# A change to a kernel

A Trainium2 kernel in raw Bass. Each change is traced through the code before it is run; then its result is given, and at the end why.

## The inputs

From the reference program:

~~~python
D_MODEL = 1024
BATCH = 1
SEQ = 256
DEPTH = 2
CTX_LEN = 256
GRID_W = 64
MLA_HEADS = 8
QK_NOPE_DIM = 64
QK_ROPE_DIM = 32
QK_HEAD_DIM = QK_NOPE_DIM + QK_ROPE_DIM
V_HEAD_DIM = 64
Q_LORA_RANK = 256
KV_LORA_RANK = 128
MLA_OUT = MLA_HEADS * V_HEAD_DIM
CONV_DIM = 512
CONV_K = 3
IN_SPLITS = [Q_LORA_RANK,
             Q_LORA_RANK + KV_LORA_RANK,
             Q_LORA_RANK + KV_LORA_RANK + QK_ROPE_DIM,
             Q_LORA_RANK + KV_LORA_RANK + QK_ROPE_DIM + CONV_DIM,
             Q_LORA_RANK + KV_LORA_RANK + QK_ROPE_DIM + 2 * CONV_DIM]
D_IN = Q_LORA_RANK + KV_LORA_RANK + QK_ROPE_DIM + 3 * CONV_DIM
KV_COL_START = Q_LORA_RANK
KV_COL_END = Q_LORA_RANK + KV_LORA_RANK + QK_ROPE_DIM
MIX_WIDTH = MLA_OUT + CONV_DIM
D_FF = 2816
N_MOD = 9
ROPE_BASE = 10000.0
EPS = 1e-6
Q_BLOCK = 128
ATTN_SCALE = 1.0 / math.sqrt(QK_HEAD_DIM)
DEPTH_2 = 1
D_MIX = D_MODEL
ML_HEADS = 4
ML_HEAD_DIM = 128
ML_WIDTH = ML_HEADS * ML_HEAD_DIM
HG_HEADS = 4
CONV_W = 3
def setup_inputs(seed=0):
    out = dict(first_inputs(seed))
    for name, value in second_inputs(seed + 1).items():
        if name != "x":
            out[name + "_2"] = value
    return out
def setup_inputs(seed=0):
    import zlib
    import numpy as np
    out = dict(_drawn_inputs(seed))
    spreads = {}
    factors = {'ctx': 3.245,
     'b_ada': 3.037,
     'q_norm_w': 8.0,
     'kv_norm_w': 8.0,
     'norm1_w_2': 2.976,
     'mlstm_norm_w_2': 14.704,
     'hgrn_lb_logits_2': 8.0,
     'hgrn_norm_w_2': 3.113,
     'norm2_w_2': 6.541}
    for name, (base, spread) in spreads.items():
        noise = np.random.default_rng([zlib.crc32(name.encode()), seed]).standard_normal(out[name].shape)
        drawn = base * np.exp(spread * noise) if base else spread * noise
        out[name] = __import__('jax').numpy.asarray(drawn.astype(out[name].dtype))
    for name, factor in factors.items():
        out[name] = (out[name] * factor).astype(out[name].dtype)
    return out
~~~

## The kernel

This version passes the check below. Parts that the changes do not touch are left out, as marked.

~~~python
from contextlib import ExitStack
import numpy as np
import concourse.bass as bass
from concourse import mybir
F32 = mybir.dt.float32
F32R = mybir.dt.float32r
U32 = mybir.dt.uint32
ACT = mybir.ActivationFunctionType
ALU = mybir.AluOpType
AX_X = mybir.AxisListType.X
P = 128
D = 1024
KC = D // P
CTX, LAT = 256, 256
T = CTX + LAT
# ... lines 16 to 24 left out
ROWS = LAT // GRID
EPS = 1e-6
SCALE = QK ** -0.5
# ... lines 28 to 32 left out
MH = 4
MSCALE = P ** -0.5
# ... lines 35 to 49 left out
EARLY_CONSTS = 3 * P + 32 + 2 * LAT + 1
CONSTS, N_CONSTS = _columns(
    [("ident", P), ("ones", P), ("sum_rows", 32), ("perm", P), ("cos", LAT), ("sin", LAT), ("eps", 1),
# ... lines 53 to 117 left out
PROJECTIONS = {
    "ml_q": lambda w, hg: 0, "ml_k": lambda w, hg: w, "hg_zf": lambda w, hg: hg + w, "hg_zb": lambda w, hg: hg + 2 * w,
    "hg_q": lambda w, hg: hg, "ml_v": lambda w, hg: 2 * w, "hg_v": lambda w, hg: hg + 3 * w,
    "ml_o": lambda w, hg: 3 * w, "hg_g": lambda w, hg: hg + 4 * w}
def build_program(nc, stream, columns_in, cond_in, x_in, ctx2_in, params_in, consts_in, out, until=None):
    with ExitStack() as stack:
# ... lines 124 to 146 left out
        with ExitStack() as shared:
            h_hi = shared.enter_context(nc.sbuf_tensor("h_hi", [P, KC, T], F32R))
# ... lines 149 to 153 left out
        bank = [stack.enter_context(nc.psum_tensor(f"bank{b}", [P, 512], F32)) for b in range(8)]
        sems = {}
        def sem(name):
            if name not in sems:
                sems[name] = stack.enter_context(nc.semaphore(name))
            return sems[name]
# ... lines 160 to 240 left out
        class Chain:
            def __init__(self, engine, name):
                self.engine, self.sem, self.n = engine, sem(name), 0
            def mark(self, instruction):
                self.n += 1
                instruction.then_inc(self.sem, 1)
                return self.n
            def wait(self, n):
                self.engine.wait_ge(self.sem, n)
            def link(self, instruction):
                self.wait(self.mark(instruction))
# ... lines 252 to 271 left out
        g_gate = arena[:, 22:24, :].rearrange("p a (b t) -> p (a b) t", b=2)
        q_hg = arena[:, 24:26, :].rearrange("p a (b t) -> p (a b) t", b=2)
        k_hg = [arena[:, 26:30, :], arena[:, 30:34, :]]
        decay = [arena[:, 34:38, :], arena[:, 12:16, :]]
        hg_scores = arena[:, 0:4, :].rearrange("p h (c t) -> p h c t", c=2)
        hg_ctx_scores = arena[:, 4:6, :]
        hg_rows = arena[:, 24:26, :].rearrange("p a (b c v) -> p (a b) c v", b=2, c=2)
        hg_out = arena[:, 16:18, :].rearrange("p a (b t) -> p (a b) t", b=2)
        hg_sums = small[:, 56:64]
        N_FACTORS = 4
        hg_factor = [[h[:, 4 * e + 2 * part:4 * e + 2 * part + 2, :].rearrange("p a (b t) -> p (a b) t", b=2)
                      for part in range(2)] for e in range(N_FACTORS)]
        hg_factors = [h[:, 4 * e:4 * e + 4, :] for e in range(N_FACTORS)]
        ml_decay = [arena[:, 26 + 2 * e:28 + 2 * e, :].rearrange("p a (b t) -> p (a b) t", b=2) for e in range(2)]
        ml_weight = [arena[:, 30 + 2 * e:32 + 2 * e, :].rearrange("p a (b t) -> p (a b) t", b=2) for e in range(2)]
        ml_rows = arena[:, 12:14, :].rearrange("p a (b c v) -> p (a b) c v", b=2, c=2)
        ml_out = arena[:, 14:16, :].rearrange("p a (b t) -> p (a b) t", b=2)
        ml_sums = small[:, 76:84]
        ml_rec = small[:, 64:68].rearrange("p (d b) -> p d b", d=2)
        ml_den = small[:, 68:72].rearrange("p (d b) -> p d b", d=2)
        ml_floor = small[:, 40:56].rearrange("p (d b h) -> p d b h", d=2, b=2)
        junk = [squares[:, n // 4, n % 4 * P:(n % 4 + 1) * P] for n in range(2 * MH)]
        gate_tmp = [arena[:, 2 + j, :] for j in range(3)]
        u_rows = [scaled[0:MH, 0, :], squares[0:MH, 2, :]]
        m_rows = [x[0:MH, 0, 0:CTX], x[0:MH, 1, 0:CTX]]
        floor_rows = [x[0:MH, 2, 0:CTX], x[0:MH, 3, 0:CTX]]
        u_cols = small[:, 0:2 * 4 * MH]
        bounds = small[:, 40:56].rearrange("p (k d c) -> p k d c", k=2, d=2)
        HALVES_B = [(name, c) for name in PROJECTIONS for c in range(4)]
        LOG_STEPS = (16, 17, 18, 19)
        V_HALVES = [n for n, (name, _) in enumerate(HALVES_B) if name.endswith("_v")]
        WIDE = ("ml_k", "hg_zf", "hg_zb", "ml_v", "hg_v")
        HG_STAGES = ["ctx0", "ctx1"] + list(range(LEVELS + 1)) + ["diagonal"]
        N_TAPS = 2 * 8
        raw_b = [[arena[:, 2 * e + part, 0:LAT] for part in range(2)] for e in range(3)]
        acc_b = [[arena[:, 6 + 2 * e + part, 0:LAT] for part in range(2)] for e in range(3)]
        product_b = [arena[:, 12 + e, 0:LAT] for e in range(3)]
        def later(n):
            return not (isinstance(n, int) and n == 0)
        def spread(j, rows):
            return const("ident", j, 1, rows=rows).broadcast_to([rows, P])
        def lat_valid(direction, c):
            if direction == 0:
                return c * P, LAT
            return 0, (c + 1) * P
        def taps(rows, cols):
            for dy in (-1, 0, 1):
                for dx in (-1, 0, 1):
                    if (dy or dx) and abs(dy) < rows:
                        r = slice(max(0, -dy), rows - max(0, dy)), slice(max(0, dy), rows - max(0, -dy))
                        c = slice(max(0, -dx), cols - max(0, dx)), slice(max(0, dx), cols - max(0, -dx))
                        yield 3 * (dy + 1) + dx + 1, (r[0], c[0]), (r[1], c[1])
        def modulation(name, kc, which):
            if name in ("norm_a", "norm_b"):
                mod, j = mods[2], ("norm_a", "norm_b").index(name)
            else:
# ... lines 328 to 365 left out
        def _(pe):
# ... lines 367 to 581 left out
            def mla_and_conv(i):
# ... lines 583 to 585 left out
                def exchange(r):
# ... lines 587 to 591 left out
                    width = LAT if r == 0 else 2 * LAT
# ... lines 593 to 626 left out
                for n in range(20):
# ... lines 628 to 635 left out
                    if n >= 16:
                        c = n - 16
                        for q in range(2):
                            last = nc.tensor.matmul(acc[:, q * LAT:(q + 1) * LAT], latent[:, 2, c * P:(c + 1) * P],
# ... lines 640 to 694 left out
            def projections():
# ... lines 696 to 699 left out
                gate, first = joint_product([bank[6][:, :], bank[0][:, 0:LAT]], [normed(0), normed(CTX)], await_chunk, 2)
# ... lines 701 to 722 left out
            def hgrn():
                for n, stage in enumerate(HG_STAGES):
# ... lines 725 to 728 left out
                    if stage in ("ctx0", "ctx1"):
                        if n == 0:
                            pe.wait_ge(sem("projected"), len(HALVES_B))
                        for hd in range(MH):
                            for c in range(2):
                                last = nc.tensor.matmul(bank[hd][:, c * LAT:(c + 1) * LAT], k[:, hd, c * P:(c + 1) * P], q[:, hd, :],
# ... lines 735 to 747 left out
                for hd in range(MH):
                    pe.wait_ge(sem("hg_ctx_moved"), hd + 1)
                    for b in range(2):
                        for c in range(4):
                            w = hg_ctx_scores[:, hd % 2, c * LAT + b * P:c * LAT + (b + 1) * P] if c < 2 else \
                                hg_scores[:, hd, c - 2, b * P:(b + 1) * P]
                            last = nc.tensor.matmul(bank[4 + hd][:, b * P:(b + 1) * P], w, v_hg[:, c, hd * P:(hd + 1) * P], start=c == 0,
                                                    stop=c == 3, skip_group_check=True)
                            if hd == b == c == 0:
                                last.then_inc(half_begun, 1)
                    last.then_inc(sem("hg_out_sum"), 1)
            def mlstm():
                pe.wait_ge(sem("late_consts"), 16)
                pe.wait_ge(sem("gate_rows"), 1)
                pe.wait_ge(sem("hg_ctx_moved"), MH)
                for d in range(2):
                    for c in range(4):
                        at = MH * (4 * d + c)
                        last = nc.tensor.matmul(bank[2][:, at:at + MH], u_rows[d][:, c * P:(c + 1) * P], const("ident", 0, MH, rows=MH),
                                                start=True, stop=True)
                    for b in range(2):
                        at = 2 * 4 * MH + MH * (2 * d + b)
                        last = nc.tensor.matmul(bank[2][:, at:at + MH], floor_rows[d][:, b * P:(b + 1) * P], const("ident", 0, MH, rows=MH),
                                                start=True, stop=True)
                last.then_inc(sem("u_turned"), 1)
                pe.wait_ge(sem("u_cols"), 1)
                pe.wait_ge(sem("conv_silu"), 2)
                def maxima(n):
                    hd, d = n // 2, n % 2
                    if n >= 2:
                        pe.wait_ge(sem("ml_decayed"), n - 1)
                    nc.tensor.matmul(bank[2 + d][:, 0:LAT], spread(hd, MH), m_rows[d], start=True, stop=True)\
                        .then_inc(sem("ml_max"), 1)
                def scores(hd):
                    if hd:
                        pe.wait_ge(sem("ml_weighted"), 2 * hd)
                    for c in range(4):
                        last = nc.tensor.matmul(bank[c // 2][:, c % 2 * LAT:(c % 2 + 1) * LAT], k_ml[:, hd, c * P:(c + 1) * P],
                                                q_ml[:, hd, :], start=c % 2 == 0, stop=c % 2 == 1, skip_group_check=True)
                    last.then_inc(sem("ml_score"), 1)
                maxima(0)
                maxima(1)
                scores(0)
                pe.wait_ge(sem("hg_out_moved"), 2 * MH)
                for hd in range(MH):
                    for b in range(2):
                        last = nc.tensor.transpose(bank[6 + hd // 2][:, hd % 2 * LAT + b * P:hd % 2 * LAT + (b + 1) * P],
                                                   hg_rows[:, hd, b, :], ident)
# ... lines 796 to 804 stand in the diff
                        pe.wait_ge(sem(f"ml_moved{d}"), hd)
                    for b in range(2):
                        chunks = [c for c in range(4) if c < 2 or lat_valid(d, c - 2)[0] <= b * P < lat_valid(d, c - 2)[1]]
                        for c in chunks:
                            last = nc.tensor.matmul(bank[4 + d][:, b * V1:(b + 1) * V1], ml_weight[d][:, c, b * P:(b + 1) * P],
                                                    v_ml[:, c, hd, :], start=c == 0, stop=c == chunks[-1], skip_group_check=True)
                    last.then_inc(sem("ml_num_sum"), 1)
                pe.wait_ge(sem("hg_gated"), MH)
                for hd in range(MH):
                    for b in range(2):
                        pe.wait_ge(sem(f"ml_scaled{b}"), hd + 1)
                        last = nc.tensor.transpose(bank[TURNED_BANK[hd]][:, b * P:(b + 1) * P], ml_rows[:, hd, b, :], ident)
                    last.then_inc(sem("ml_turned"), 1)
            def conv_ffn():
                def pair(p):
                    j, at = p % PAIRS, AT["up", p]
                    pe.wait_ge(sem("up_moved"), p + 1)
                    full_wait(pe, at)
                    for gv in range(2):
                        for kc in range(KC):
                            if gv == 0 and p == 0:
                                pe.wait_ge(sem("h_ready"), h_before("norm_b") + kc + 1)
                            last = nc.tensor.matmul(bank[PAIR_BANKS[j][gv]][:, 0:LAT], raw[at % RING][:, kc, gv * P:(gv + 1) * P],
                                                    h[:, kc, CTX:], start=kc == 0, stop=kc == KC - 1)
                            if gv == kc == 0:
                                last.then_inc(unit_begun, 1)
                    last.then_inc(sem("up_sum"), 1)
# ... lines 832 to 859 left out
        def _(act):
# ... lines 861 to 886 left out
            def raw_high(name, kc):
# ... lines 888 to 891 left out
                for which, a, b in halves(name):
                    nc.scalar.activation(areas[RAW_AREA[name]][0](kc)[:, a:b], x[:, kc, a:b], ACT.Copy, scale=scales[:, kc, which:which + 1])\
                        .then_inc(sem("raw_high"), 1)
            def delayed_norm(name, first, second, third):
# ... lines 896 to 903 left out
                nc.scalar.activation(norm_rms[:, 0:(T - t0) // P], sum_bank(name)[:, 0:(T - t0) // P], ACT.Sqrt, bias=const("eps"),
                                     scale=1.0 / D).then_inc(sem("rms_ready"), 1)
# ... lines 906 to 925 left out
            def modulate(name, kc):
                hi = areas[OPERAND_AREA[name]][0]
                t0 = START[name]
                if t0 == 0 and kc < KC:
                    act.wait_ge(sem("h_scaled"), h_before(name) + kc + 1)
                    s, b = modulation(name, kc, 1)
                    own.mark(nc.scalar.activation(scaled[:, kc % N_SCALED, 0:CTX], scaled[:, kc % N_SCALED, 0:CTX], ACT.Identity, bias=b, scale=s))
# ... lines 933 to 936 left out
            def norm(name, squared=0, then=None):
# ... lines 938 to 942 left out
                nc.scalar.activation(norm_rms[:, 0:(T - t0) // P], bank[SUM_BANK][:, 0:(T - t0) // P], ACT.Sqrt, bias=const("eps"),
                                     scale=1.0 / D).then_inc(sem("rms_ready"), 1)
# ... lines 945 to 948 left out
                for kc in range(KC + 1):
                    if t0 == 0 and kc < KC:
                        act.wait_ge(sem("h_scaled"), h_before(name) + kc + 1)
                        s, b = modulation(name, kc, 1)
                        own.mark(nc.scalar.activation(squares[:, kc % 4, 0:CTX], squares[:, kc % 4, 0:CTX], ACT.Identity, bias=b, scale=s))
# ... lines 954 to 958 left out
            def swiglu(name, norm_name, norm_after):
# ... lines 960 to 963 left out
                def delayed_silu(p=0):
                    act.wait_ge(sem("gate_scaled"), RAW_UNITS * DELAYED_FFN.index(norm_name) + p + 1)
                    for which, a, b in halves(norm_name):
                        last = nc.scalar.activation(squares[:, p, a:b], squares[:, p, a:b], ACT.Silu, bias=delayed_bias[p][0][which])
                        own.mark(last) if which else None
                    own.wait(own.n)
                    last.then_inc(sem("silu_ready"), 1)
                def high(p, j):
                    act.wait_ge(sem("pair_moved"), p + (UP * f + 4))
                    nc.scalar.activation(hidden_parts(name, p)[0][:, t0:], squares[:, j, t0:], ACT.Copy).then_inc(sem("hidden_high"), 1)
# ... lines 974 to 977 left out
                for p in range(1, UP):
                    at = AT[f"up{name}", p]
                    if p == 1 and norm_name in DELAYED:
                        delayed_silu(0)
                        high(0, 0)
# ... lines 983 to 994 left out
                    high(p - 1, (p - 1) % PAIRS)
                last = (UP - 1, (UP - 1) % PAIRS)
                down(name, norm_after, lambda: silu(*last), lambda: high(*last), then=THEN.get(norm_after))
# ... lines 998 to 1021 left out
            def mla_and_conv(i):
                tag, t0 = f"mix{i}", CTX if i == DEPTH - 1 else 0
                delayed_norm(f"norm2{i}", *(AT[f"in{i}", j] for j in range(3)))
                for n in range(16):
# ... lines 1026 to 1037 left out
                    if n == 9:
                        for j, width in ((0, QR), (1, KVR)):
                            first = t0 if j == 0 else 0
                            act.wait_ge(sem(f"latent_norm_sum{tag}"), j + 1)
                            nc.scalar.activation(latent_rms[:, j, first:], bank[j][:, 0:T - first], ACT.Sqrt, bias=const("eps"),
                                                 scale=1.0 / width).then_inc(sem(f"latent_rms{tag}"), 1)
# ... lines 1044 to 1056 left out
                for n in range(len(units) + 2):
# ... lines 1058 to 1061 left out
                    if n < len(units):
# ... lines 1063 to 1066 left out
                        nc.scalar.activation(probs[:, n % 3, 0:keys], bank[SCORE_BANKS[n % 3]][:, 0:keys], ACT.Exp,
                                             bias=small[:, n % 4:n % 4 + 1], scale=SCALE,
# ... lines 1069 to 1078 left out
            def gate_rows():
                act.wait_ge(sem("gate_abs"), 1)
                own.link(nc.scalar.activation(gate_tmp[0], gate_tmp[0], ACT.Exp, scale=-1.0))
                nc.scalar.activation(gate_tmp[0], gate_tmp[0], ACT.Ln, bias=const("ones", 0, 1)).then_inc(sem("gate_log"), 1)
            def move(n):
# ... lines 1084 to 1086 left out
                if name == "ml_q":
                    last = nc.scalar.activation(q_raw[:, c, :], acc[:, 0:LAT], ACT.Copy)
                elif name == "ml_k":
                    last = nc.scalar.activation(k_raw[:, c, :], acc[:, :], ACT.Copy)
                elif name in ("hg_zf", "hg_zb"):
                    d = int(name == "hg_zb")
                    own.mark(nc.scalar.activation(decay[d][:, c, :], acc[:, :], ACT.Sigmoid))
                    last = nc.scalar.activation(k_hg[d][:, c, :], acc[:, :], ACT.Sigmoid, scale=-1.0)
                elif name == "hg_q":
                    last = nc.scalar.activation(q_hg[:, c, :], acc[:, 0:LAT], ACT.Silu)
# ... lines 1097 to 1101 left out
                elif name == "ml_o":
                    last = nc.scalar.activation(o_gate[:, c, :], acc[:, 0:LAT], ACT.Sigmoid)
                else:
                    last = nc.scalar.activation(g_gate[:, c, :], acc[:, 0:LAT], ACT.Silu)
                last.then_inc(sem("projected"), 1)
            def projections():
                act.wait_ge(sem("bound_logits"), 1)
                for k in range(2):
                    own.link(nc.scalar.activation(bounds[:, k, :, :], small[:, 56:64].rearrange("p (d c) -> p d c", d=2), ACT.Sigmoid,
                                                  scale=-1.0 if k else 1.0))
                nc.scalar.activation(small[:, 33:34], bounds[:, 0, 0, 0:1], ACT.Copy).then_inc(sem("bounds"), 1)
                for n in range(len(HALVES_B) + 2):
# ... lines 1114 to 1117 left out
                    if n - 2 in V_HALVES:
                        m = V_HALVES.index(n - 2)
                        act.wait_ge(sem("value_turned"), m + 1)
                        target, scale = (v_ml[:, :, m, 0:P], 1.0) if m < 4 else (v_hg[:, :, m % 4 * P:(m % 4 + 1) * P], MSCALE)
                        nc.scalar.activation(target, bank[4][:, :].rearrange("p (c f) -> p c f", c=4), ACT.Copy, scale=scale)\
# ... lines 1123 to 1125 left out
                    if n in LOG_STEPS:
                        own.wait(own.n)
                        d, pair = divmod(LOG_STEPS.index(n), 2)
                        for cc in (2 * pair, 2 * pair + 1):
                            nc.scalar.activation(decay[d][:, cc, :], decay[d][:, cc, :], ACT.Ln, bias=bounds[:, 0, d, cc:cc + 1],
                                                 scale=bounds[:, 1, d, cc:cc + 1]).then_inc(sem("log_decay"), 1)
            def hgrn():
                for n, stage in enumerate(HG_STAGES):
                    q, k = hg_factor[n % N_FACTORS]
                    if stage in ("ctx0", "ctx1"):
# ... lines 1136 to 1138 left out
                        own.mark(nc.scalar.activation(q, decay[d][:, :, CTX:], ACT.Exp))
                        for hd in range(MH):
                            total = decay[d][:, hd, CTX - 1:CTX] if d == 0 else decay[d][:, hd, 0:1]
                            last = nc.scalar.activation(k[:, hd, :], decay[d][:, hd, 0:CTX], ACT.Exp, bias=total, scale=-1.0)
                            own.mark(last) if hd < MH - 1 else None
                        own.wait(own.n)
                        last.then_inc(sem("hg_exp"), 1)
                    elif stage != "diagonal":
                        act.wait_ge(sem("hg_differences"), n - 1)
                        nc.scalar.activation(hg_factors[n % N_FACTORS], hg_factors[n % N_FACTORS], ACT.Exp).then_inc(sem("hg_exp"), 1)
                for what, count in ((q_ml, 4), (k_ml, 8)):
                    act.wait_ge(sem("qk_conv"), count)
                    nc.scalar.activation(what, what, ACT.Silu).then_inc(sem("conv_silu"), 1)
                for hd in range(MH):
                    act.wait_ge(sem("hg_product"), 2)
                    if hd >= 2:
                        act.wait_ge(sem("hg_out_sum"), hd - 1)
                    nc.scalar.activation(hg_ctx_scores[:, hd % 2, :], bank[hd][:, :], ACT.Copy).then_inc(sem("hg_ctx_moved"), 1)
                    if hd >= 2:
                        convert(AT["out", 0], hd - 2)
                nc.scalar.activation(small[:, 72:73], const("eps"), ACT.Sqrt)
                for hd in range(MH):
                    act.wait_ge(sem("hg_out_sum"), hd + 1)
                    for b in range(2):
                        own.mark(nc.scalar.activation(junk[2 * hd + b], bank[4 + hd][:, b * P:(b + 1) * P], ACT.Square,
                                                      accum_out=hg_sums[:, 2 * hd + b:2 * hd + b + 1]))
                own.wait(own.n)
                nc.scalar.activation(hg_sums, hg_sums, ACT.Sqrt, bias=const("eps"), scale=1.0 / P).then_inc(sem("hg_rms"), 1)
# ... lines 1167 to 1179 stand in the diff
                        if c == 0:
# ... lines 1181 to 1190 stand in the diff
                nc.scalar.activation(ml_sums, ml_sums, ACT.Sqrt, bias=const("eps"), scale=1.0 / P).then_inc(sem("ml_rms"), 1)
                act.wait_ge(sem("ml_rinv"), 1)
                for hd in range(MH):
                    nc.scalar.activation(ml_rows[:, hd, 0, :], ml_rows[:, hd, 0, :], ACT.Copy, scale=ml_sums[:, 2 * hd:2 * hd + 1])\
                        .then_inc(sem("ml_scaled0"), 1)
                for hd in range(MH):
                    high("ml", hd)
                out_product("out", "norm_b")
            def num_out(n):
                hd, d = n // 2, n % 2
                if d == 0:
                    act.wait_ge(sem("ml_rec"), n + 1)
                    for b in range(2):
                        last = nc.scalar.activation(ml_rows[:, hd, b, :], bank[4][:, b * V1:b * V1 + P], ACT.Copy, scale=ml_rec[:, 0, b:b + 1])
                        if b == 0:
                            own.mark(last)
                    own.wait(own.n)
                    last.then_inc(sem("ml_moved0"), 1)
                else:
                    act.wait_ge(sem("ml_moved1"), hd + 1)
                    for b in range(2):
                        own.mark(nc.scalar.activation(junk[2 * hd + b], ml_rows[:, hd, b, :], ACT.Square,
                                                      accum_out=ml_sums[:, 2 * hd + b:2 * hd + b + 1]))
            def high(part, hd):
                act.wait_ge(sem(f"{part}_gated"), hd + 1)
                source, chunk = (hg_out, hd) if part == "hg" else (ml_out, MH + hd)
                nc.scalar.activation(h_hi[:, chunk, CTX:], source[:, hd, :], ACT.Copy).then_inc(sem("out_high"), 1)
            def conv_ffn():
                def move(p, j, first=False):
# ... lines 1220 to 1222 left out
                    for part in range(2):
                        source = bank[PAIR_BANKS[j][part]][:, 0:LAT]
                        nc.scalar.activation(raw_b[j][part], source, ACT.Copy)
                        centre = param("ffn_conv", 4 * 2 * FC + part * FC + p, 1)
                        last = nc.scalar.activation(acc_b[j][part], source, ACT.Copy, scale=centre)
# ... lines 1228 to 1231 left out
                def high(p, j):
                    act.wait_ge(sem("product_b"), p + 4)
                    nc.scalar.activation(hidden_hi[:, p, CTX:], product_b[j], ACT.Copy).then_inc(sem("hidden_high"), 1)
# ... lines 1235 to 1239 left out
                for p in range(UP - 3):
                    high(p, p % PAIRS)
# ... lines 1242 to 1245 left out
                high(UP - 3, (UP - 3) % PAIRS)
                last = (UP - 1, (UP - 1) % PAIRS)
                down("", "final2", lambda: gate(*last), lambda: high(UP - 2, (UP - 2) % PAIRS), lambda: high(*last))
# ... lines 1249 to 1273 left out
        def _(dve):
# ... lines 1275 to 1277 left out
            def convert(at, sub, chunks=KC):
                buffer = At.half % 2
                dve.wait_ge(half_high, At.half + 1)
                nc.vector.tensor_tensor(w_lo[:, buffer, 0:chunks, :], raw[at % RING][:, 0:chunks, sub * P:(sub + 1) * P],
                                        w_hi[:, buffer, 0:chunks, :].bitcast(F32), ALU.subtract).then_inc(half_ready, 1)
                At.half += 1
            def side(b):
# ... lines 1285 to 1288 left out
                bias = param("b_ada0", 2 * j, 2 * n).rearrange("p (n q) -> p n q", q=2).unsqueeze(3).broadcast_to([P, n, 2, 2])
                nc.vector.tensor_tensor(mods[0][:, 2 * j:2 * (j + n), :].rearrange("p (n q) c -> p n q c", q=2),
                                        turned, bias, ALU.add).then_inc(sem("side_done"), 1)
# ... lines 1292 to 1297 left out
            def column(n):
# ... lines 1299 to 1301 left out
                bias = param("b_mod" if name == "mod" else f"b_{name}", j, 1)
                for c in range(conditions(COLUMNS[n])):
# ... lines 1304 to 1306 left out
                    nc.vector.tensor_tensor_reduce(column_products[at % 2], columns_raw[n % COLUMN_RING][:, :], cond_rows[:, c, :], 1.0, bias,
                                                   ALU.mult, ALU.add, mods[list(SIDES).index(name)][:, j, c:c + 1])\
# ... lines 1309 to 1315 left out
            def factors(which, j, weight):
                shift = KC * 3 * j
                modulated_by(which, shift, 2 * KC)
                own.link(nc.vector.scalar_tensor_tensor(scales[:, :, :], mods[which][:, shift + KC:shift + 2 * KC, :], 1.0,
                                                        param(*weight).unsqueeze(2).broadcast_to([P, KC, 2]), ALU.add, ALU.mult))
# ... lines 1321 to 1331 left out
            def raw_low(name, kc):
                for k, (which, a, b) in enumerate(halves(name)):
                    hi, lo = (part(kc)[:, a:b] for part in areas[RAW_AREA[name]])
                    dve.wait_ge(sem("raw_high"), raw_parts(name, kc) + k + 1)
                    nc.vector.scalar_tensor_tensor(lo, x[:, kc, a:b], scales[:, kc, which:which + 1], hi.bitcast(F32), ALU.mult, ALU.subtract)\
                        .then_inc(sem("raw_ready"), 1)
            def add_square(name, kc):
# ... lines 1339 to 1341 left out
                nc.vector.tensor_tensor(square_sum[:, t0:], square_sum[:, t0:], squares[:, kc % 4, t0:], ALU.add).then_inc(sem("square_added"), 1)
            def delayed_norm(name, first, second, third):
# ... lines 1344 to 1361 left out
                for kc in range(KC + 2):
# ... lines 1363 to 1367 left out
                    if 1 <= kc <= KC:
# ... lines 1369 to 1371 left out
                        nc.vector.tensor_scalar(target, target, s, b, ALU.mult, ALU.add).then_inc(sem("h_lat_ready"), 1)
                    if kc >= 2:
                        c = kc - 2
                        dve.wait_ge(sem("h_high"), before + c + 1)
                        nc.vector.tensor_tensor(lo(c)[:, t0:], scaled[:, c % N_SCALED, t0:], hi(c)[:, t0:].bitcast(F32), ALU.subtract)\
# ... lines 1377 to 1386 left out
            def norm(name, then=None):
# ... lines 1388 to 1406 left out
                for kc in range(KC + 2):
# ... lines 1408 to 1412 left out
                    if 1 <= kc <= KC:
# ... lines 1414 to 1416 left out
                        nc.vector.tensor_scalar(target, target, s, b, ALU.mult, ALU.add)\
                            .then_inc(sem("h_lat_ready" if split else "h_ready"), 1)
                    if split and kc >= 2:
# ... lines 1420 to 1423 left out
                        nc.vector.tensor_tensor(lo(c)[:, t0:], squares[:, c % 4, t0:], hi(c)[:, t0:].bitcast(F32), ALU.subtract)\
                            .then_inc(sem("h_ready"), 1)
            def swiglu(name, norm_name):
# ... lines 1427 to 1436 left out
                def delayed_product(p=0):
                    dve.wait_ge(sem("bias_moved"), DELAYED.index(norm_name) + 1)
                    dve.wait_ge(sem("silu_ready"), UP * f + p + 1)
                    for which, a, b in halves(norm_name):
                        last = nc.vector.scalar_tensor_tensor(squares[:, p, a:b], squares[:, 3, a:b], delayed_bias[p][1][which],
                                                              squares[:, p, a:b], ALU.add, ALU.mult)
                        own.mark(last) if which else None
                    own.wait(own.n)
                    last.then_inc(sem("pair_moved"), 1)
                def rest(p, j):
                    dve.wait_ge(sem("hidden_high"), p + (UP * f + 1))
                    hi, lo = hidden_parts(name, p)
                    nc.vector.tensor_tensor(lo[:, t0:], squares[:, j, t0:], hi[:, t0:].bitcast(F32), ALU.subtract)\
# ... lines 1450 to 1476 left out
            def update_chunk(name, kc, t0):
                dve.wait_ge(sem("acc_ready"), KC * BANKED.index(name) + kc + 1)
                acc = bank[OUT_BANK[kc]]
                for start, which in ((0, 1), (CTX, 0)):
                    if start >= t0:
                        last = nc.vector.scalar_tensor_tensor(x[:, kc, start:start + CTX], acc[:, start - t0:start - t0 + CTX],
                                                              gates[:, kc, which:which + 1], x[:, kc, start:start + CTX],
                                                              ALU.mult, ALU.add)
# ... lines 1485 to 1528 left out
            def mla_and_conv(i):
                tag, t0 = f"mix{i}", CTX if i == DEPTH - 1 else 0
                def delayed_latents(u=0):
                    dve.wait_ge(sem(f"latent_sum{tag}"), 2 * u + 2)
                    for sub in range(2):
# ... lines 1534 to 1537 left out
                        for which, a, b in (((1, 0, CTX),) if first == 0 else ()) + ((0, CTX, T),):
                            last = nc.vector.tensor_scalar(target[:, a:b], target[:, a:b], delayed_bias[u][sub][which], None, ALU.add)
                            own.mark(last) if which else None
# ... lines 1541 to 1550 left out
                def rope(r):
# ... lines 1552 to 1555 left out
                    cos = const("cos")[R].unsqueeze(1).broadcast_to([ROPE, n, LAT])
                    sin = const("sin")[R].unsqueeze(1).broadcast_to([ROPE, n, LAT])
                    turned = rope_tmp[R, 0:n * LAT].rearrange("p (n t) -> p n t", n=n)
                    own.mark(nc.vector.tensor_tensor(turned, bank[ROPE_BANK[r]][R, 0:n * LAT].rearrange("p (n t) -> p n t", n=n), sin, ALU.mult))
                    own.link(nc.vector.tensor_tensor(f, f, cos, ALU.mult))
                    nc.vector.tensor_tensor(f, f, turned, ALU.add).then_inc(sem(f"roped{tag}"), 1)
# ... lines 1562 to 1589 left out
                for n in range(len(units) + 3):
# ... lines 1591 to 1605 left out
                    if 0 <= m < len(units) and m % 2:
# ... lines 1607 to 1609 left out
                        high = h_hi[:, hd // 2, tc * P:(tc + 1) * P]
                        own.link(nc.vector.tensor_copy(high, out_))
                        nc.vector.tensor_tensor(h_lo[:, hd // 2, tc * P:(tc + 1) * P], out_, high.bitcast(F32),
                                                ALU.subtract).then_inc(sem(f"attended{tag}"), 1)
                    if n in CONV_STEPS[i]:
                        c = CONV_STEPS[i].index(n)
                        dve.wait_ge(sem(f"conv_high{tag}"), c + 1)
                        nc.vector.tensor_tensor(h_lo[:, 4 + c, t0:], squares[:, c, t0:], h_hi[:, 4 + c, t0:].bitcast(F32), ALU.subtract)\
                            .then_inc(sem(f"conv_out{tag}"), 1)
            def bounds_of_decay():
                logits = param("lb").rearrange("p (d l c) -> p d l c", d=2, l=2)
                nc.vector.tensor_tensor(small[:, 56:64].rearrange("p (d c) -> p d c", d=2), logits[:, :, 0, :], logits[:, :, 1, :],
                                        ALU.subtract).then_inc(sem("bound_logits"), 1)
# ... lines 1623 to 1625 left out
            def gate_rows(part):
# ... lines 1627 to 1629 left out
                maxima = [rms[0:MH, :], rinv[0:MH, :]]
# ... lines 1631 to 1633 left out
                elif part == 1:
                    dve.wait_ge(sem("gate_log"), 1)
                    own.link(nc.vector.scalar_tensor_tensor(log_f, g, 0.0, log_f, ALU.min, ALU.subtract))
                elif part == 2:
                    own.mark(nc.vector.tensor_copy(sums[0], log_f[32:32 + MH, :]))
                    own.mark(nc.vector.tensor_copy(segments(sums[1], False), segments(log_f[96:96 + MH, :], True)))
                    own.link(nc.vector.tensor_copy(segments(u_back, False), segments(g[64:64 + MH, :], True)))
                elif part == 3:
                    for d in range(2):
                        own.link(nc.vector.tensor_tensor_scan(sums[d], sums[d], sums[d], 0.0, ALU.add, ALU.bypass))
                elif part == 4:
                    own.mark(nc.vector.tensor_tensor(u_rows[0], g[0:MH, :], sums[0], ALU.subtract))
                    own.link(nc.vector.tensor_tensor(u_back, u_back, sums[1], ALU.subtract))
                elif part == 5:
                    for d, u in enumerate((u_rows[0], u_back)):
                        own.link(nc.vector.tensor_tensor_scan(maxima[d], u, u, 0.0, ALU.max, ALU.bypass))
                elif part == 6:
                    for d in range(2):
                        own.link(nc.vector.scalar_tensor_tensor(sums[d][:, CTX:], maxima[d][:, CTX:], -1.0, sums[d][:, CTX:],
                                                                ALU.mult, ALU.subtract))
                else:
                    own.mark(nc.vector.tensor_copy(segments(u_rows[1], False), segments(u_back, True)))
                    for a, rows in ((maxima, m_rows), (sums, floor_rows)):
                        own.mark(nc.vector.tensor_copy(rows[0], a[0][:, CTX:]))
                        own.mark(nc.vector.tensor_copy(rows[1], a[1][:, CTX:][:, ::-1]))
                    own.wait(own.n)
                    nc.vector.memset(small[:, 39:40], 0.0).then_inc(sem("gate_rows"), 1)
            def qk_conv(group, c):
# ... lines 1662 to 1664 left out
                for source, target, rows, cols in windows:
                    source, target = (a.rearrange("p (r c) -> p r c", c=cols) for a in (source, target))
                    own.link(nc.vector.tensor_scalar(target, source, param("qk_conv", KC * 4 + 4 * group + c, 1), None, ALU.mult))
                    for tap, (ro, co), (ri, ci) in taps(rows, cols):
                        to = target[:, ro, co]
                        own.link(nc.vector.scalar_tensor_tensor(to, source[:, ri, ci], param("qk_conv", KC * tap + 4 * group + c, 1), to,
                                                                ALU.mult, ALU.add))
                dve.sem_inc(sem("qk_conv"), 1)
            def decay_sums(d, c):
                dve.wait_ge(sem("bounds"), 1)
                dve.wait_ge(sem("projected"), 16)
                own.mark(nc.vector.tensor_scalar(k_hg[d][:, c, :], k_hg[d][:, c, :], bounds[:, 1, d, c:c + 1], None, ALU.mult))
                dve.wait_ge(sem("log_decay"), 4 * d + c + 1)
                for s in range(2):
                    part = decay[d][:, c, s * CTX:(s + 1) * CTX]
                    part = part[:, ::-1] if d else part
                    nc.vector.tensor_tensor_scan(part, part, part, 0.0, ALU.add, ALU.bypass).then_inc(sem("decay_summed"), 1)
            def projections():
                own.link(nc.vector.memset(v_ml[:, :, :, P:V1], 1.0))
                dve.wait_ge(sem("gate_sum"), 1)
                own.link(nc.vector.tensor_scalar(squares[:, 3, :], bank[6][:, :], param("gate_b"), None, ALU.add))
# ... lines 1686 to 1695 left out
            def hgrn():
# ... lines 1697 to 1702 left out
                def differences(n):
# ... lines 1704 to 1711 left out
                    shape = [P, MH, LAT // (2 * size), size]
# ... lines 1713 to 1715 left out
                    for out_, a, c in ((q[:, :, :, 1, :], f[:, :, :, 1, :], last_left), (k[:, :, :, 0, :], last_left, f[:, :, :, 0, :]),
                                       (q[:, :, :, 0, :], b[:, :, :, 0, :], first_right), (k[:, :, :, 1, :], first_right, b[:, :, :, 1, :])):
                        if last is not None:
                            own.mark(last)
                        last = nc.vector.tensor_tensor(out_, a, c, ALU.subtract)
                    last.then_inc(sem("hg_differences"), 1)
                def scale(n):
                    stage = HG_STAGES[n]
                    q, k = hg_factor[n % N_FACTORS]
                    if stage == "diagonal":
                        nc.vector.tensor_tensor(k, k_hg[0][:, :, CTX:], k_hg[1][:, :, CTX:], ALU.add).then_inc(sem("hg_scaled"), 1)
# ... lines 1727 to 1731 left out
                    else:
                        kb = blocks(k, 1 << stage)
                        for d in range(2):
                            source = blocks(k_hg[d][:, :, CTX:], 1 << stage)
                            last = nc.vector.tensor_tensor(kb[:, :, :, d, :], kb[:, :, :, d, :], source[:, :, :, d, :], ALU.mult)
                            if d == 0:
                                own.mark(last)
                    own.wait(own.n)
                    last.then_inc(sem("hg_scaled"), 1)
                def place(n):
                    stage = HG_STAGES[n]
                    dve.wait_ge(sem("hg_product"), n + 1)
                    for c in range(2):
# ... lines 1745 to 1750 left out
                            last = nc.vector.copy_predicated(hg_scores[:, :, c, c * P:(c + 1) * P], mask, scores)
                        if c == 0:
                            own.mark(last)
                    own.wait(own.n)
                    last.then_inc(sem("hg_placed"), 1)
                dve.wait_ge(sem("projected"), len(HALVES_B))
                own.link(nc.vector.memset(hg_scores, 0.0))
                scale(0)
                differences(2)
                scale(1)
                for n in range(3, len(HG_STAGES)):
                    differences(n)
                    scale(n - 1)
                    if n >= 4:
                        place(n - 2)
                place(len(HG_STAGES) - 2)
                scale(len(HG_STAGES) - 1)
                place(len(HG_STAGES) - 1)
                for sub in range(2):
                    convert(AT["out", 0], sub)
            def mlstm():
                dve.wait_ge(sem("u_turned"), 1)
                own.link(nc.vector.tensor_copy(small[:, 40:56], bank[2][:, 2 * 4 * MH:3 * 4 * MH]))
                nc.vector.tensor_copy(u_cols, bank[2][:, 0:2 * 4 * MH]).then_inc(sem("u_cols"), 1)
                dve.wait_ge(sem("u_cols"), 1)
# ... lines 1776 to 1781 stand in the diff
                                                              bank[2 + d][:, c * P:(c + 1) * P], ALU.add, ALU.subtract)
                        if c == 0:
                            own.mark(last)
                    own.wait(own.n)
                    last.then_inc(sem("ml_masked"), 1)
                def weigh(n):
                    hd, d = n // 2, n % 2
                    dve.wait_ge(sem("ml_score"), hd + 1)
                    dve.wait_ge(sem("ml_decayed"), n + 1)
                    if n >= 2:
                        dve.wait_ge(sem("ml_num_sum"), n - 1)
                    own.mark(nc.vector.scalar_tensor_tensor(ml_weight[d][:, 0:2, :], bank[0][:, :].rearrange("p (c t) -> p c t", c=2), MSCALE,
                                                            ml_decay[d][:, 0:2, :], ALU.mult, ALU.mult))
                    for c in range(2):
                        a, b = lat_valid(d, c)
                        last = nc.vector.scalar_tensor_tensor(ml_weight[d][:, 2 + c, a:b], bank[1][:, c * LAT + a:c * LAT + b], MSCALE,
                                                              ml_decay[d][:, 2 + c, a:b], ALU.mult, ALU.mult)
                        if c == 0:
                            own.mark(last)
                    own.wait(own.n)
                    last.then_inc(sem("ml_weighted"), 1)
                def hg_norm():
                    dve.wait_ge(sem("hg_rms"), 1)
                    own.link(nc.vector.reciprocal(hg_sums, hg_sums))
                    for hd in range(MH):
                        for b in range(2):
                            nc.vector.tensor_scalar(hg_rows[:, hd, b, :], bank[4 + hd][:, b * P:(b + 1) * P],
                                                    hg_sums[:, 2 * hd + b:2 * hd + b + 1], None, ALU.mult).then_inc(sem("hg_out_moved"), 1)
                def num_out(n):
# ... lines 1811 to 1819 left out
                    if d == 1:
                        dve.wait_ge(sem("ml_rec"), n + 1)
                        dve.wait_ge(sem("ml_moved0"), hd + 1)
                        for b in range(2):
                            last = nc.vector.scalar_tensor_tensor(ml_rows[:, hd, b, :], num[:, b, 0:P], ml_rec[:, 1, b:b + 1],
                                                                  ml_rows[:, hd, b, :], ALU.mult, ALU.add)
                            if b == 0:
                                own.mark(last)
                        own.wait(own.n)
                        last.then_inc(sem("ml_moved1"), 1)
                def gated(part, hd):
                    if part == "hg":
                        out_, gate, weight, turned = hg_out, g_gate, "hg_norm", bank[6 + hd // 2][:, hd % 2 * LAT:(hd % 2 + 1) * LAT]
                        dve.wait_ge(sem("hg_turned"), hd // 2 * 2 + 2)
                    else:
                        out_, gate, weight, turned = ml_out, o_gate, "ml_norm", bank[TURNED_BANK[hd]][:, 0:LAT]
# ... lines 1836 to 1840 left out
                for n in range(2 * MH):
# ... lines 1842 to 1844 left out
                    if n < MH:
                        gated("hg", n)
# ... lines 1847 to 1862 left out
            def out_rest(j):
                source = hg_out[:, j, :] if j < MH else ml_out[:, j - MH, :]
                dve.wait_ge(sem("out_high"), j + 1)
                nc.vector.tensor_tensor(h_lo[:, j, CTX:], source, h_hi[:, j, CTX:].bitcast(F32), ALU.subtract).then_inc(sem("mixed_b"), 1)
            def conv_ffn():
                def convolve(p, j):
                    k = 0
                    dve.wait_ge(sem("up_moved"), p + 4)
                    for tap, (ro, co), (ri, ci) in taps(ROWS, GRID):
                        for part in range(2):
# ... lines 1873 to 1877 left out
                            nc.vector.scalar_tensor_tensor(acc[:, ro, co], source[:, ri, ci], w, acc[:, ro, co], ALU.mult, ALU.add)\
# ... lines 1879 to 1885 left out
                def rest(p, j):
                    dve.wait_ge(sem("product_b"), p + 4)
                    dve.wait_ge(sem("hidden_high"), p + (UP * len(FFNS) + 1))
                    nc.vector.tensor_tensor(hidden_lo[:, p, CTX:], product_b[j], hidden_hi[:, p, CTX:].bitcast(F32), ALU.subtract)\
# ... lines 1890 to 1903 left out
            own.mark(nc.vector.memset(mods[1][:, LAT_ONLY["ada1"]:, 1], 0.0))
            own.mark(nc.vector.memset(mods[2][:, LAT_ONLY["mod"]:, 1], 0.0))
# ... lines 1906 to 1935 left out
        def _(pool):
            own = Chain(pool, "gpsimd_own")
            def add_squares(name):
                n, t0 = NORM_AT[name], START[name]
                pool.wait_ge(sem("norm_summed"), n) if n else None
                for kc in range(1, ADDED):
# ... lines 1942 to 1945 left out
                    nc.gpsimd.tensor_tensor(square_sum[:, t0:], first, squares[:, kc % 4, t0:], ALU.add).then_inc(sem("square_added"), 1)
            add_squares("norm10")
            for i in range(DEPTH):
                tag, t0 = f"mix{i}", CTX if i == DEPTH - 1 else 0
                add_squares(f"norm2{i}")
                def conv(c):
# ... lines 1952 to 1959 left out
                    for tap, to, source in ((0, slice(1, None), slice(0, -1)), (2, slice(0, -1), slice(1, None))):
                        own.link(nc.gpsimd.tensor_scalar(term, u, w(tap), None, ALU.mult))
                        own.link(nc.gpsimd.tensor_tensor(y[:, :, to], y[:, :, to], term[:, :, source], ALU.add))
# ... lines 1963 to 2006 left out
def lay_consts():
# ... lines 2008 to 2017 left out
    t = np.arange(LAT)
# ... lines 2019 to 2034 left out
def lay_stream(a):
# ... lines 2036 to 2065 left out
    hg = 4 * width + 4 * MH
    for j in range(4):
        out[AT["gate", 0], :, :, 32 * j:32 * j + MH] = rows(w[:, 4 * width + MH * j:4 * width + MH * (j + 1)])
    by_columns("in", np.concatenate([w[:, first(width, hg):first(width, hg) + width] for first in PROJECTIONS.values()], 1))
# ... lines 2070 to 2092 left out
def kernel(**inputs):
# ... lines 2094 to 2098 left out
    out = nc.dram_tensor("out", (P, KC, LAT), F32, kind="ExternalOutput").ap()
# ... lines 2100 to 2102 left out
    return np.ascontiguousarray(out.transpose(1, 0, 2).reshape(D, LAT).T)[None]
~~~

## The check

Each version is built for the chip and then run in the instruction-level simulator with its race detector on. The run must end, and the outputs must be finite and agree with the reference within bounds. A version can fail by a data race, a semaphore race, a deadlock, NaN or inf, wrong values, a read of memory that it has not written, or a refusal by the build. The simulator fills memory that was never written with NaN and refuses most reads of bytes that still belong to an earlier tile.

## Change 1, to the kernel above

~~~diff
--- before.py
+++ after.py
@@ -796,9 +796,9 @@
                     last.then_inc(sem("hg_turned"), 1)
                 for n in range(2 * MH):
                     hd, d = n // 2, n % 2
-                    pe.wait_ge(sem("ml_weighted"), n + 1)
                     if n + 2 < 2 * MH:
                         maxima(n + 2)
+                    pe.wait_ge(sem("ml_weighted"), n + 1)
                     if d == 1 and hd + 1 < MH:
                         scores(hd + 1)
                     if n >= 2:
@@ -1167,13 +1167,13 @@
             def mlstm():
                 act.wait_ge(sem("u_cols"), 1)
                 nc.scalar.activation(small[:, 40:56], small[:, 40:56], ACT.Exp).then_inc(sem("ml_floor"), 1)
-                for n in range(2 * MH):
+                def decays(n):
                     hd, d = n // 2, n % 2
                     act.wait_ge(sem("ml_masked"), n + 1)
                     open_chunk = (2, P, LAT) if d == 0 else (3, 0, P)
                     for c, a, b in ((0, 0, LAT), (1, 0, LAT), open_chunk):
                         u = u_cols[:, MH * (4 * d + c) + hd:MH * (4 * d + c) + hd + 1]
-                        nc.scalar.activation(ml_decay[d][:, c, a:b], bank[2 + d][:, a:b], ACT.Exp, bias=u, scale=-1.0)
+                        own.mark(nc.scalar.activation(ml_decay[d][:, c, a:b], bank[2 + d][:, a:b], ACT.Exp, bias=u, scale=-1.0))
                     for c in range(2):
                         block_ = ml_decay[d][:, 2 + c, c * P:(c + 1) * P]
                         last = nc.scalar.activation(block_, block_, ACT.Exp)
@@ -1181,10 +1181,15 @@
                             own.mark(last)
                     own.wait(own.n)
                     last.then_inc(sem("ml_decayed"), 1)
+                decays(0)
+                decays(1)
+                for n in range(2 * MH):
+                    if n + 2 < 2 * MH:
+                        decays(n + 2)
                     if n >= 1:
                         num_out(n - 1)
-                    if 2 <= n < 2 + MH:
-                        high("hg", n - 2)
+                    if 1 <= n < 1 + MH:
+                        high("hg", n - 1)
                 nc.scalar.activation(small[:, 72:73], const("eps"), ACT.Sqrt)
                 num_out(2 * MH - 1)
                 own.wait(own.n)
@@ -1776,6 +1781,8 @@
                 def mask(n):
                     hd, d = n // 2, n % 2
                     dve.wait_ge(sem("ml_max"), n + 1)
+                    if n >= 2:
+                        dve.wait_ge(sem("ml_weighted"), n - 1)
                     for c in range(2):
                         u = u_cols[:, MH * (4 * d + 2 + c) + hd:MH * (4 * d + 2 + c) + hd + 1]
                         last = nc.vector.scalar_tensor_tensor(ml_decay[d][:, 2 + c, c * P:(c + 1) * P], const("causal", d * P, P), u,
~~~

### Trace

1. The diff, hunk by hunk.
- Hunk 1 (PE, `mlstm` loop): `pe.wait_ge(sem("ml_weighted"), n + 1)` moves from before `maxima(n + 2)` to after it. Touches `bank[2 + d]`, `ml_max`, `ml_decayed`, `ml_weighted`.
- Hunk 2 (ACT): the loop body becomes `decays(n)`; the three Exp activations that read `bank[2 + d]` and write `ml_decay[d]` get `own.mark`.
- Hunk 3 (ACT): `decays(0)`, `decays(1)` come first; trip n runs `decays(n + 2)`, then `num_out(n - 1)`, then `high("hg", n - 1)` for n = 1..4 instead of `high("hg", n - 2)` for n = 2..5. Touches `ml_masked`, `ml_decayed`, `ml_rec`, `ml_moved0`, `ml_moved1`, `hg_gated`, `out_high`, `h_hi`.
- Hunk 4 (DVE, `mask(n)`): a new wait `ml_weighted >= n - 1` for n >= 2, before the write of `ml_decay[d]`.

No new buffer, shape or operand appears; space and operand legality are unchanged.

2. Hunk 1: is `bank[2 + d]` still free when `maxima(n + 2)` overwrites it? With m = n + 2, `maxima(m)` waits `ml_decayed >= m - 1 = n + 1`, the completion of `decays(n)`. The readers of the previous contents are `mask(n)` on DVE and the three Exp reads in `decays(n)` on ACT. `decays(n)` starts with `act.wait_ge(sem("ml_masked"), n + 1)`, and `ml_masked` rises on the last instruction of `mask(n)`, after `own.wait(own.n)` covers c = 0. The three ACT reads now carry marks, and `own.wait(own.n)` stands before `last.then_inc(sem("ml_decayed"), 1)`. Trips: n = 0 gives `maxima(2)` on bank 2, wait 1; n = 3 gives `maxima(5)` on bank 3, wait 4; n = 5 gives `maxima(7)`, wait 6. `weigh` reads banks 0 and 1 only. The `ml_decayed` wait covers both readers.

3. Hunk 1, what follows the moved wait. `scores(hd + 1)` and the numerator matmuls into `bank[4 + d]` still come after `ml_weighted >= n + 1`. At n = 1, `scores(1)` itself waits `ml_weighted >= 2`. `ml_max` still rises once per `maxima`, 8 times in PE order. Unchanged there.

4. Hunk 4: write after read on `ml_decay[d]`. `mask(m)` overwrites the diagonal blocks that `weigh(m - 2)` read. Before the change the order came through PE: `ml_weighted >= m - 1`, then `maxima(m)`, then `ml_max`. That path is gone, and the new wait restores the value directly: `mask(2)` waits 1 (`weigh(0)`), `mask(5)` waits 4 (`weigh(3)`), `mask(7)` waits 6 (`weigh(5)`). `ml_weighted` rises on the last instruction of `weigh`, after `own.wait(own.n)` for the other two. ACT's writes in `decays(m)` follow `ml_masked >= m + 1`, so they also follow `weigh(m - 2)`. Only DVE increments `ml_weighted`, so each value names one event. The wait can be met only if DVE issues `weigh(m - 2)` before `mask(m)`. The old path forces that: `mask(m)` waited on `ml_max >= m + 1`, which came after `weigh(m - 2)`, on one in-order DVE queue. No self-deadlock arises here.

5. Hunk 2: the marks. `own.n` grows by 4 per `decays` instead of 1, and the printed ACT waits in `mlstm` and `num_out` use `own.wait(own.n)`, so the count stays consistent. Each marked activation carried no `then_inc` before. One detail: `last = activation(...)` for c = 1 is called before `own.wait(own.n)` in the source, and `then_inc` after it; the marks added here simply join the count that this wait takes. The ACT queue is strict FIFO according to the Trainium skill ("PSUM — Partial Sum Buffer").

6. Hunk 3: can the new ACT order close a cycle? ACT now runs D0, D1, then n = 0: D2; n = 1: D3, `num_out(0)`, `high(hg,0)`; n = 2: D4, `num_out(1)`, `high(hg,1)`; n = 3: D5, `num_out(2)`, `high(hg,2)`; up to n = 5: D7, `num_out(4)`. Before, D(k) stood ahead of `num_out(k - 1)`; now D(k) stands ahead of `num_out(k - 3)`.
Needs of D(k): `mask(k)`, which needs `weigh(k - 2)` and `maxima(k)`, issued in PE trip k - 2.
- D2: `maxima(2)` in PE trip 0 needs D0; `mask(2)` needs `weigh(0)`. PE trip 0 follows `hg_out_moved >= 8` and the hg transposes, which need `hg_rms`, set by ACT in `hgrn`, before `mlstm`.
- D3 (before `num_out(0)`): `maxima(3)` at the head of PE trip 1; PE trip 0 has no `ml_moved` wait. `weigh(1)` needs `ml_score >= 1`, `ml_decayed >= 2`. Free.
- D4 (before ACT `num_out(1)`, after `num_out(0)`): `maxima(4)` heads PE trip 2, before its `ml_moved0 >= 1` wait. `weigh(2)` needs `scores(1)` from PE trip 1 and `ml_num_sum >= 1`. Free.
- D5 (after `num_out(1)`): PE trip 2 must finish, needing `ml_moved0 >= 1` from ACT `num_out(0)`, already done. `weigh(3)` needs `ml_num_sum >= 2`.
- D6 (after `num_out(2)`, trip 4): PE trip 3 needs `ml_moved1 >= 1` from DVE `num_out(1)`, which needs `ml_moved0 >= 1`. Met.
- D7 (after `num_out(3)`): PE trip 4 needs `ml_moved0 >= 2`, from ACT `num_out(2)`. Met.
On the printed PE and ACT lines no cycle exists.

7. The DVE order. Lines 1842 to 1844 and 1847 to 1862, which place `mask`, `weigh` and DVE `num_out` in the loop, are left out. What do the printed lines constrain? DVE `num_out(j)` for odd j waits `ml_moved0 >= hd + 1`, from ACT `num_out(j - 1)`, which now stands behind D(j + 2), so behind `mask(j + 2)`. A cycle forms exactly if DVE issues `num_out(j)` before `mask(j + 2)`, j = 1, 3, 5. From step 4, `weigh(j)` precedes `mask(j + 2)`. `mask(j + 2)` and the numerator of j both became available in PE trip j, `maxima` first, so either DVE order was possible in the passing code. The printed lines show no such cycle and do not exclude it. Likewise `high(hg, hd)` now waits `hg_gated >= hd + 1` after D(hd + 3), while `gated("hg", n)` sits in DVE trip n; D(hd + 4) follows it on ACT, and `weigh(hd + 4)` cannot precede trip hd unless DVE runs four weighs ahead. Relative to the D sequence, `high(hg, hd)` moved later (it stood after D(hd + 2)), so this wait is relaxed.

8. `high("hg", ...)` indices and data. n = 1..4 gives hd = 0..3, each once and in order, so `out_high` counts 1..4 as `out_rest(j)` expects. It reads `hg_out[:, hd, :]` behind `hg_gated`. It writes `h_hi[:, hd, CTX:]`; earlier PE readers of the factor area finished before ACT's `hg_out_sum >= 4` wait in `hgrn`. `ml_rec` and `ml_rows` orderings lie inside `num_out`, with waits unchanged. `junk` and `ml_sums` are written in the same order. On ACT, `ml_decay` (arena 26..30) is first written by D0 at the same place as before.

9. Weighing. No race, count mismatch or illegal operand was found. The one open point is the possible deadlock of step 7, which depends on left-out DVE lines; nothing printed shows it. The riskiest new access is `mask(n)` and `decays(n)` overwriting `ml_decay[d]` while `weigh(n - 2)` reads it, closed by `dve.wait_ge(sem("ml_weighted"), n - 1)`. The forecast is a pass, with a hang as the main alternative.

Verdict before the run: it passes the check (chance of passing: 66 in 100).

### Result

The version passed the check. It also gave the right result on a Trainium2 chip.

## Why change 1 passed

A near version failed with a data race:

~~~text
PsumBankConflict: PSUM bank conflict (core 0): DVE READ(bank2) and the earlier PE WRITE(bank2) both use PSUM bank 2, partitions 0-31, and nothing orders them: the earlier instruction is PE instruction #9230 and engine DVE is only synchronized with PE instructions through #9229.
Prior Instruction I-11615 :  PE Matmult out=[dt.float32@bank2_set+256:[[512, 128], [1, 256]]] in=[dt.float32@x_set+512:[[4096, 4], [1, 256]], dt.float32@consts_set:[[929, 4], [0, 128]]] start_tensor_calc=True stop_tensor_calc=True tile_size=(32, 128) tile_position=(0, 0)  update:S[ml_max]++1
[cut]
~~~

From that version to this one:

~~~diff
--- before.py
+++ after.py
@@ -298,6 +298,4 @@
         u_cols = small[:, 0:2 * 4 * MH]
         bounds = small[:, 40:56].rearrange("p (k d c) -> p k d c", k=2, d=2)
-        def ml_maxima(n, a=0, b=LAT):
-            return bank[2 + n // 2 % 2][:, n % 2 * LAT + a:n % 2 * LAT + b]
         HALVES_B = [(name, c) for name in PROJECTIONS for c in range(4)]
         LOG_STEPS = (16, 17, 18, 19)
@@ -777,7 +775,7 @@
                 def maxima(n):
                     hd, d = n // 2, n % 2
-                    if n >= 4:
-                        pe.wait_ge(sem("ml_decayed"), n - 3)
-                    nc.tensor.matmul(ml_maxima(n), spread(hd, MH), m_rows[d], start=True, stop=True)\
+                    if n >= 2:
+                        pe.wait_ge(sem("ml_decayed"), n - 1)
+                    nc.tensor.matmul(bank[2 + d][:, 0:LAT], spread(hd, MH), m_rows[d], start=True, stop=True)\
                         .then_inc(sem("ml_max"), 1)
                 def scores(hd):
@@ -791,6 +789,4 @@
                 maxima(1)
                 scores(0)
-                maxima(2)
-                maxima(3)
                 pe.wait_ge(sem("hg_out_moved"), 2 * MH)
                 for hd in range(MH):
@@ -801,9 +797,9 @@
                 for n in range(2 * MH):
                     hd, d = n // 2, n % 2
+                    if n + 2 < 2 * MH:
+                        maxima(n + 2)
                     pe.wait_ge(sem("ml_weighted"), n + 1)
                     if d == 1 and hd + 1 < MH:
                         scores(hd + 1)
-                    if n + 4 < 2 * MH:
-                        maxima(n + 4)
                     if n >= 2:
                         pe.wait_ge(sem(f"ml_moved{d}"), hd)
@@ -1178,5 +1174,5 @@
                     for c, a, b in ((0, 0, LAT), (1, 0, LAT), open_chunk):
                         u = u_cols[:, MH * (4 * d + c) + hd:MH * (4 * d + c) + hd + 1]
-                        own.mark(nc.scalar.activation(ml_decay[d][:, c, a:b], ml_maxima(n, a, b), ACT.Exp, bias=u, scale=-1.0))
+                        own.mark(nc.scalar.activation(ml_decay[d][:, c, a:b], bank[2 + d][:, a:b], ACT.Exp, bias=u, scale=-1.0))
                     for c in range(2):
                         block_ = ml_decay[d][:, 2 + c, c * P:(c + 1) * P]
@@ -1786,8 +1782,10 @@
                     hd, d = n // 2, n % 2
                     dve.wait_ge(sem("ml_max"), n + 1)
+                    if n >= 2:
+                        dve.wait_ge(sem("ml_weighted"), n - 1)
                     for c in range(2):
                         u = u_cols[:, MH * (4 * d + 2 + c) + hd:MH * (4 * d + 2 + c) + hd + 1]
                         last = nc.vector.scalar_tensor_tensor(ml_decay[d][:, 2 + c, c * P:(c + 1) * P], const("causal", d * P, P), u,
-                                                              ml_maxima(n, c * P, (c + 1) * P), ALU.add, ALU.subtract)
+                                                              bank[2 + d][:, c * P:(c + 1) * P], ALU.add, ALU.subtract)
                         if c == 0:
                             own.mark(last)
~~~

The most exposed access is `maxima(n + 2)`, which now writes `bank[2 + d]` ahead of the `ml_weighted` wait. Its own `pe.wait_ge(sem("ml_decayed"), n - 1)` holds it until `decays(n)` has finished, and `decays(n)` starts behind `ml_masked`, so both the DVE and the ACT readers of that bank are done. Each direction owns a whole bank, so one result at a time lives in it.

The near version's `ml_maxima(n)` packed results 0 and 1 into columns 0:256 and 256:512 of bank 2. `mask(0)` waits only `ml_max >= 1`, which covers `maxima(0)` and not `maxima(1)`. The message fits: I-11615 writes `bank2_set+256` and increments `ml_max`, and DVE is synchronized through PE #9229, one short of #9230. The write is `maxima(1)`: `x_set+512` is `m_rows[1]`, and `consts_set` without an offset fits `spread(0, MH)`. The message is cut before it names the read; in the printed code the DVE read of bank 2 that waits for `maxima(0)` alone is `mask(0)`, first on columns 0:128.

The rule comes from the message and from the Trainium skill ("PSUM — Partial Sum Buffer"): two engines on one bank and 32-partition quadrant collide even on disjoint columns. The near version on a chip: not run. In this version `maxima(1)` goes to bank 3.

The second exposed place, `mask(n)` overwriting `ml_decay[d]` under `weigh(n - 2)`, is held by `dve.wait_ge(sem("ml_weighted"), n - 1)`.

The trace in hindsight. Steps 2 and 4 decided it; their wait values recount correctly. Step 5 says "`own.n` grows by 4 per `decays` instead of 1"; that holds, since the printed `if c == 0:` gives one mark and the change adds three. Step 8 is loose in "`h_hi[:, hd, CTX:]`; earlier PE readers of the factor area": the factors are views of `h`, and whether `h_hi` aliases `h` is left out. Step 7 rested on left-out DVE lines; the finished run settles that no cycle forms there. Steps 2 and 4 are loose where they let `ml_masked`, `ml_decayed` and `ml_weighted` rise after `own.wait(own.n)`: that is the order of the Python calls, and the instruction that carries the increment is issued before the wait, as step 5 notes.

To carry over. When a matmul into a PSUM bank is issued earlier, list every other engine's read or write of that bank and 32-partition quadrant, not only of the same columns, and check that each is ordered against the matmul's write. For a wait that moves past an instruction, find which orders ran through it and where each is restored.
